# A change to a kernel

A Trainium2 kernel in Tile for eight cores. Each change is traced through the code before it is run; then its result is given, and at the end why.

## The inputs

From the reference program:

~~~python
D_MODEL = 2048
BATCH = 1
SEQ = 256
DEPTH = 1
CHUNK = 64
Q_BLOCK = 128
FOX_HEADS = 8
FOX_HEAD_DIM = 128
FOX_WIDTH = FOX_HEADS * FOX_HEAD_DIM
HG_HEADS = 8
HG_KEY_DIM = 128
HG_VAL_DIM = 128
HG_KW = HG_HEADS * HG_KEY_DIM
HG_VW = HG_HEADS * HG_VAL_DIM
PEER_HEADS = 8
PEER_NKEYS = 128
PEER_EXPERTS = PEER_NKEYS * PEER_NKEYS
PEER_DKEY = 256
PEER_HALF = PEER_DKEY // 2
PEER_TOPK = 16
PEER_TOK_BLOCK = 128
EPS = 1e-6
SPLIT_SIZES = (FOX_WIDTH, FOX_WIDTH, FOX_WIDTH, FOX_HEADS,
               HG_KW, HG_KW, HG_VW, HG_VW,
               D_MODEL, D_MODEL)
N_IN = sum(SPLIT_SIZES)
kernel_name = "fox_hgrn2_peer_gated_hybrid"
_drawn_inputs = setup_float32
def setup_float32(seed: int = 0) -> dict:
    key = jax.random.key(0)
    ks = jax.random.split(key, 16)
    f32 = jnp.float32
    nrm = lambda k, shape, s: (jax.random.normal(k, shape, f32) * s)
    return {
        "x": nrm(ks[0], (BATCH, SEQ, D_MODEL), 1.0),
        "norm1_g": 1.0 + nrm(ks[1], (DEPTH, D_MODEL), 0.02),
        "w_in": nrm(ks[2], (DEPTH, D_MODEL, N_IN), D_MODEL ** -0.5),
        "fox_f_bias": 2.0 + nrm(ks[3], (DEPTH, FOX_HEADS), 0.1),
        "hg_lb_logits": nrm(ks[4], (DEPTH + 1, HG_KW), 0.1),
        "hg_norm_g": 1.0 + nrm(ks[5], (DEPTH, HG_VW), 0.02),
        "w_a_up": nrm(ks[6], (DEPTH, FOX_WIDTH, D_MODEL), FOX_WIDTH ** -0.5),
        "w_b_up": nrm(ks[7], (DEPTH, HG_VW, D_MODEL), HG_VW ** -0.5),
        "w_o": nrm(ks[8], (DEPTH, D_MODEL, D_MODEL), D_MODEL ** -0.5),
        "norm2_g": 1.0 + nrm(ks[9], (DEPTH, D_MODEL), 0.02),
        "peer_wq": nrm(ks[10], (DEPTH, D_MODEL, PEER_HEADS * PEER_DKEY), D_MODEL ** -0.5),
        "peer_keys": nrm(ks[11], (DEPTH, PEER_HEADS, 2, PEER_NKEYS, PEER_HALF), PEER_HALF ** -0.5),
        "peer_u": nrm(ks[12], (DEPTH, PEER_EXPERTS, D_MODEL), D_MODEL ** -0.5),
        "peer_v": nrm(ks[13], (DEPTH, PEER_EXPERTS, D_MODEL), (PEER_HEADS * PEER_TOPK) ** -0.5),
        "norm_f_g": 1.0 + nrm(ks[14], (D_MODEL,), 0.02),
    }
def setup_float32(seed=0):
    import zlib
    import numpy as np
    out = dict(_drawn_inputs(seed))
    spreads = {}
    factors = {'norm1_g': 4.518,
     'fox_f_bias': 3.882,
     'hg_lb_logits': 8.0,
     'hg_norm_g': 21.357,
     'norm2_g': 64.0,
     'norm_f_g': 7.763}
    for name, (base, spread) in spreads.items():
        noise = np.random.default_rng([zlib.crc32(name.encode()), seed]).standard_normal(out[name].shape)
        drawn = base * np.exp(spread * noise) if base else spread * noise
        out[name] = __import__('jax').numpy.asarray(drawn.astype(out[name].dtype))
    for name, factor in factors.items():
        out[name] = (out[name] * factor).astype(out[name].dtype)
    return out
def setup_inputs():
    return {k: jnp.asarray(v).astype(jnp.bfloat16) for k, v in setup_float32(0).items()}
~~~

## The kernel

This version passes the check below.

~~~python
from contextlib import ExitStack
import numpy as np
import ml_dtypes
import concourse.bass as bass
import concourse.tile as tile
from concourse import mybir
BF = mybir.dt.bfloat16
F32 = mybir.dt.float32
U8 = mybir.dt.uint8
U32 = mybir.dt.uint32
ALU = mybir.AluOpType
AF = mybir.ActivationFunctionType
AX = mybir.AxisListType
RG = [list(range(8))]
EPS = 1e-6
NEG = -1.0e30
S4, S8 = 24, 7
ALL = ("core_a", "core_b", "hbm")
def input_shard_spec():
    return {
        "hg_lb_logits": (None, ALL),
        "hg_norm_g": (None, ALL),
        "fox_f_bias": (None, ALL),
        "w_a_up": (None, None, ALL),
        "w_b_up": (None, None, ALL),
        "w_o": (None, None, ALL),
        "norm2_g": (None, ALL),
        "peer_wq": (None, None, ALL),
        "peer_keys": (None, ALL, None, None, None),
        "peer_u": (None, ALL, None),
        "peer_v": (None, ALL, None),
    }
def _tables():
    idx = np.arange(128)
    ident = np.eye(128)
    sel = np.zeros((128, 64))
    sel[idx, idx % 16] = 1
    sel[idx, 32 + 16 + idx % 16] = 1
    cm = np.where(idx[None] <= idx[:, None], 0.0, NEG)
    tri = (idx[:, None] <= idx[None]).astype(np.float32)
    cb = np.concatenate([ident, np.tile(idx[None], (128, 1)), cm, tri, sel], axis=1).astype(ml_dtypes.bfloat16)
    s, t = idx[:, None], idx[None]
    ms = []
    for h in (64, 32, 16, 8):
        same = s // (2 * h) == t // (2 * h)
        ms.append(same & (s % (2 * h) < h) & (t % (2 * h) >= h))
    ms.append((s // 8 == t // 8) & (s <= t))
    cu = np.concatenate(ms, axis=1).astype(np.uint8)
    return cb, cu
def kernel(tc, ins, outs):
    E = mybir.EngineType
    with tc.manual_schedule(engines={E.PE, E.Activation, E.DVE, E.SP, E.Pool}):
        _body(tc, ins, outs)
def _body(tc, ins, outs):
    nc = tc.nc
    cb_np, cu_np = _tables()
    cb_d = nc.inline_tensor(cb_np, name="tab_cb")
    cu_d = nc.inline_tensor(cu_np, name="tab_cu")
    V, S, G, T = nc.vector, nc.scalar, nc.gpsimd, nc.tensor
    class Exchange:
        def __init__(self, dests):
            self.cm = tc.collective(replica_groups=RG, shared_outs=[d for d in dests], sems=len(dests))
            self.cc = self.cm.__enter__()
            self.n = 0
        def send(self, o, i, kind, pat, sizes=None):
            sem = self.cc.sems[self.n]
            self.n += 1
            inc = self.cc.remote_dma_broadcast_einops(o, i, remote_sem=sem, sizes=sizes, **{kind: pat})
            return sem, inc, o
        def wait(self, h):
            self.cc.wait_inc(h[0], h[1], acquire=[h[2]])
        def close(self):
            self.cm.__exit__(None, None, None)
    with ExitStack() as top:
        const = top.enter_context(tc.sbuf_pool(name="const", bufs=1))
        psum = top.enter_context(tc.psum_pool(name="psum", bufs=1))
        long = top.enter_context(tc.sbuf_pool(name="long", bufs=1))
        big = top.enter_context(tc.sbuf_pool(name="big", bufs=1))
        nbig = [0]
        def slot(shape, dt=BF, tag="s4", bufs=S4):
            nbig[0] += 1
            return big.tile(shape, dt, name=f"{tag}_{nbig[0]}", tag=tag, bufs=bufs)
        def s8(shape, dt=BF):
            return slot(shape, dt, "s8", S8)
        nps = [0]
        def ps(shape, dt=F32, tag="ps", bufs=6):
            nps[0] += 1
            return psum.tile(shape, dt, name=f"ps{nps[0]}", tag=tag, bufs=bufs)
        epa = ExitStack()
        pa = epa.enter_context(tc.sbuf_pool(name="pa", bufs=1, side="right"))
        cb = const.tile([128, 576], BF, name="cb")
        cu = pa.tile([128, 5, 128], U8, name="cu")
        ident, iota, cmask = (cb[:, i * 128 : i * 128 + 128] for i in range(3))
        sel = [cb[:, 512:544], cb[:, 544:576]]
        loads = []
        def ld(out, in_, win=0, after=None):
            h = nc.sync.dma_start(out=out, in_=in_)
            for name in ([loads[-win]] if win else []) + ([after.ins.name] if after is not None else []):
                tc.add_manual_dep(
                    h.ins, name,
                    mybir.DependencyInfo(mybir.DependencyClass.Sync, mybir.DependencyReason.DATA),
                    reason="bounds the loads in flight",
                )
            loads.append(h.ins.name)
        xn = s8([128, 2, 2048])
        x0 = ins["x"][0]
        ld(cb[:], cb_d[:, :])
        ld(xn[:, 0, :], x0[0:128, :])
        g1n = pa.tile([16, 128], BF, name="g1n")
        S.dma_start(out=g1n[:], in_=ins["norm1_g"][0].rearrange("(k p) -> k p", p=128))
        ld(xn[:, 1, :], x0[128:256, :])
        lbl = pa.tile([128, 2], BF, name="lbl")
        S.dma_start(out=lbl[:], in_=ins["hg_lb_logits"][:, :].rearrange("l k -> k l"))
        fb = pa.tile([128, 1], BF, name="fb")
        S.dma_start(out=fb[:], in_=ins["fox_f_bias"][:, :].to_broadcast([128, 1]))
        pid = nc.sync.partition_id()
        w0 = ins["w_in"][0].rearrange("(k p) n -> p k n", p=128)
        W = {}
        def wload(name, off, stride, n, win=0):
            t = slot([128, 16, n]) if n == 128 else s8([128, 16, n])
            for h in range(1 if n < 256 else 2):
                ks = slice(0, 16) if n < 256 else slice(h * 8, h * 8 + 8)
                ld(t[:, ks, :], w0[:, ks, bass.ds(pid * stride + off, n)], win=win)
            W[name] = t
        wload("hf", 3080 + 1024, 128, 128)
        wload("hq", 3080, 128, 128)
        wload("ga", 7176, 256, 256)
        wfv = pa.tile([128, 16, 129], BF, name="w_fv")
        ld(wfv[:, :, 0:128], w0[:, :, bass.ds(pid * 128 + 2048, 128)])
        ld(wfv[:, :, 128:129], w0[:, :, bass.ds(pid + 3072, 1)])
        wload("fq", 0, 128, 128)
        wload("fk", 1024, 128, 128)
        ld(cu[:].rearrange("p a b -> p (a b)"), cu_d[:, :])
        wload("hi", 3080 + 2048, 128, 128)
        gbc = pa.tile([128, 128], BF, name="gbc")
        ld(gbc[:], ins["hg_norm_g"][:, :].to_broadcast([128, 128]))
        wload("hg", 3080 + 3072, 128, 128)
        wload("gb", 9224, 256, 256, 2)
        wa = slot([128, 8, 256])
        ld(wa[:], ins["w_a_up"][0].rearrange("(k p) n -> p k n", p=128), win=2)
        wb = slot([128, 8, 256])
        ld(wb[:], ins["w_b_up"][0].rearrange("(k p) n -> p k n", p=128), win=2)
        u0 = ins["peer_u"][0]
        v0 = ins["peer_v"][0]
        UN = {}
        PT = (1, 2, 3)
        def uload(i, after=None):
            UN[i] = slot([128, 2048])
            u = u0[i * 128 : i * 128 + 128, :]
            if i not in PT:
                uv = u.rearrange("(m j) (a f) -> a j m f", m=4, a=4)
                for a in range(4):
                    ld(
                        UN[i][a * 32 : a * 32 + 32, :].rearrange("p (m f) -> p m f", m=4), uv[a],
                        win=0 if after is not None else 8, after=after if a == 0 else None,
                    )
            else:
                ld(UN[i][:], u, win=5 if i == 1 else 2, after=after)
        UT = {}
        def uhalf(i, g, act):
            if g == 0:
                UT[i] = slot([128, 16, 128])
            tp = ps([128, 8, 128], BF, tag="tr", bufs=2)
            un = UN[i][:].rearrange("p (q k) -> p k q", k=16)
            for k in range(8):
                T.transpose(tp[:, k, :], un[:, g * 8 + k], ident)
            if act:
                S.copy(UT[i][:, g * 8 : g * 8 + 8, :], tp[:])
            else:
                V.tensor_copy(UT[i][:, g * 8 : g * 8 + 8, :], tp[:])
        def ublocks(i):
            UT[i] = slot([128, 8, 128, 2])
            V.transpose(
                UT[i][:].rearrange("p k j s -> p (k j s)").bitcast(U32).rearrange("p (k m j) -> p m k j", k=8, m=4),
                UN[i][:].bitcast(U32).rearrange("p (m q k) -> p m k q", m=4, k=8),
            )
        def ut(i, k):
            return UT[i][:, k, :] if i in PT else UT[i][:, k // 2, :, k % 2]
        xo = long.tile([128, 2, 256], BF, name="xo")
        g2 = long.tile([128, 2], BF, name="g2")
        kn = long.tile([128, 2, 128], BF, name="kn")
        oaA = slot([128, 8, 256])
        obA = slot([128, 8, 256])
        mgA = [slot([128, 8, 256]) for _ in range(2)]
        hiA = [slot([128, 8, 256]) for _ in range(2)]
        ssA = long.tile([8, 256], F32, name="ssA")
        x1A = long.tile([128, 8, 64], BF, name="x1A")
        X1 = Exchange([oaA[:], obA[:], mgA[0][:], mgA[1][:], hiA[0][:], hiA[1][:], ssA[:], x1A[:]])
        neghalf = const.tile([128, 2], F32, name="neghalf")
        G.memset(neghalf[:], -0.5)
        onesf = const.tile([128, 128], F32, name="onesf")
        G.memset(onesf[:], 1.0)
        ones = const.tile([128, 1], BF, name="ones")
        G.memset(ones[:], 1.0)
        one_t = pa.tile([128, 256], F32, name="one_t")
        G.memset(one_t[:], 1.0)
        AT = pa.tile([128, 3, 128], BF, name="AT")
        G.memset(AT[:], 0.0)
        identf = const.tile([128, 128], F32, name="identf")
        G.tensor_copy(identf[:], ident)
        trif = pa.tile([128, 128], F32, name="trif")
        G.tensor_copy(trif[:], cb[:, 384:512])
        ident2 = const.tile([128, 128], BF, name="ident2")
        iota8 = const.tile([128, 128, 8], BF, name="iota8")
        S.preload_act_table_set("sigmoid_and_others")
        junk = slot([128, 2048])
        ss1 = pa.tile([128, 2], F32, name="ss1")
        for tt in range(2):
            S.activation(junk[:], xn[:, tt, :], AF.Square, accum_out=ss1[:, tt : tt + 1])
        g1p = ps([128, 16], BF)
        g1T = pa.tile([128, 16], F32, name="g1T")
        hT = s8([128, 16, 256])
        ms1 = pa.tile([128, 2], F32, name="ms1")
        rstd = pa.tile([128, 2], F32, name="rstd")
        for tt in range(2):
            for g in range(2):
                xp = ps([128, 8, 128], BF)
                for kk in range(8):
                    k = g * 8 + kk
                    T.transpose(xp[:, kk, :], xn[:, tt, k * 128 : k * 128 + 128], ident)
                if tt + g == 0:
                    T.transpose(g1p[:], g1n[:], ident[:16, :16])
                    V.tensor_copy(g1T[:], g1p[:])
                if tt + g == 2:
                    V.tensor_scalar(ms1[:], ss1[:], 1.0 / 2048, EPS, ALU.mult, ALU.add)
                V.tensor_tensor(
                    hT[:, g * 8 : g * 8 + 8, tt * 128 : tt * 128 + 128],
                    xp[:],
                    g1T[:, g * 8 : g * 8 + 8].unsqueeze(2).to_broadcast([128, 8, 128]),
                    ALU.mult,
                )
        G.tensor_tensor(rstd[:], ms1[:], neghalf[:], ALU.pow)
        lbd = pa.tile([128, 1], F32, name="lbd")
        V.tensor_tensor(lbd[:], lbl[:, 0:1], lbl[:, 1:2], ALU.subtract)
        lb = pa.tile([128, 1], F32, name="lb")
        S.activation(lb[:], lbd[:], AF.Sigmoid)
        oml = pa.tile([128, 1], F32, name="oml")
        V.tensor_scalar(oml[:], lb[:], -1.0, 1.0, ALU.mult, ALU.add)
        noml = pa.tile([128, 1], F32, name="noml")
        V.tensor_scalar(noml[:], lb[:], 1.0, None, ALU.subtract)
        fbf = pa.tile([128, 1], F32, name="fbf")
        V.tensor_copy(fbf[:], fb[:])
        def z_cols(w, c0=0):
            p = ps([128, 256])
            for k in range(16):
                T.matmul(p[:], lhsT=w[:, k, c0 : c0 + 128], rhs=hT[:, k, :], start=k == 0, stop=k == 15)
            return p
        def z_rows(w, n):
            p = ps([128, 2, n])
            for tt in range(2):
                for k in range(16):
                    T.matmul(
                        p[:, tt, :], lhsT=hT[:, k, tt * 128 : tt * 128 + 128], rhs=w[:, k, :n],
                        start=k == 0, stop=k == 15,
                    )
            return p
        phf = ps([128, 256])
        rstdh = pa.tile([128, 2], F32, name="rstdh")
        dg = pa.tile([128, 2, 128], F32, name="dg")
        rbp = ps([128, 256])
        for k in range(16):
            T.matmul(phf[:], lhsT=W["hf"][:, k, :], rhs=hT[:, k, :], start=k == 0, stop=k == 15)
            if k == 11:
                for tt in range(2):
                    G.tensor_scalar(dg[:, tt, :], identf[:], rstd[:, tt : tt + 1], None, ALU.mult)
                    T.matmul(
                        rbp[:, tt * 128 : tt * 128 + 128], lhsT=onesf[:], rhs=dg[:, tt, :], start=True, stop=True
                    )
        rbc = pa.tile([128, 256], F32, name="rbc")
        V.tensor_copy(rbc[:], rbp[:])
        zhf = pa.tile([128, 256], F32, name="zhf")
        V.tensor_tensor(zhf[:], phf[:], rbc[:], ALU.mult)
        sgf = pa.tile([128, 256], F32, name="sgf")
        S.activation(sgf[:], zhf[:], AF.Sigmoid)
        V.tensor_scalar(rstdh[:], rstd[:], 0.5, None, ALU.mult)
        G.tensor_scalar(ident2[:], ident, 2.0, None, ALU.mult)
        fg = pa.tile([128, 256], F32, name="fg")
        V.tensor_scalar(fg[:], sgf[:], oml[:], lb[:], ALU.mult, ALU.add)
        kin = pa.tile([128, 256], F32, name="kin")
        V.tensor_scalar(kin[:], sgf[:], noml[:], oml[:], ALU.mult, ALU.add)
        p = z_cols(W["hq"])
        zhq = pa.tile([128, 256], F32, name="zhq")
        V.tensor_tensor(zhq[:], p[:], rbc[:], ALU.mult)
        sgq = pa.tile([128, 256], F32, name="sgq")
        S.activation(sgq[:], zhq[:], AF.Sigmoid)
        S.preload_act_table_set("natural_log_exp_and_others")
        logf = pa.tile([128, 256], F32, name="logf")
        S.activation(logf[:], fg[:], AF.Ln)
        b = pa.tile([128, 256], F32, name="b")
        V.tensor_tensor_scan(b[:], one_t[:], logf[:], 0.0, ALU.mult, ALU.add)
        th = {}
        def gate_z(nme, ct):
            if nme not in th:
                th[nme] = (
                    slot([128, 2, 256], F32, "s2", 4),
                    slot([128, 2, 256], F32, "s2", 4),
                )
            p = z_cols(W[nme], ct * 128)
            V.tensor_tensor(th[nme][0][:, ct, :], p[:], rbc[:], ALU.mult)
        def gate_t(nme, ct):
            z, t = th[nme]
            S.activation(t[:, ct, :], z[:, ct, :], AF.Tanh, scale=0.5)
        gate_z("ga", 0)
        gate_z("ga", 1)
        pfv = z_rows(wfv, 129)
        zf = pa.tile([128, 2], F32, name="zf")
        V.tensor_tensor(zf[:], pfv[:, :, 128], rstd[:], ALU.mult)
        V.tensor_scalar(zf[:], zf[:], fbf[:], None, ALU.add)
        az = pa.tile([128, 2], F32, name="az")
        S.activation(az[:], zf[:], AF.Abs)
        S.activation(az[:], az[:], AF.Exp, scale=-1.0)
        S.activation(az[:], az[:], AF.Ln, bias=1.0)
        zneg = pa.tile([128, 2], F32, name="zneg")
        V.tensor_scalar(zneg[:], zf[:], -1.0, 0.0, ALU.mult, ALU.max)
        qin = pa.tile([128, 256], F32, name="qin")
        G.tensor_tensor(qin[:], zhq[:], sgq[:], ALU.mult)
        G.tensor_copy(iota8[:], iota.unsqueeze(2).to_broadcast([128, 128, 8]))
        fv = pa.tile([128, 2, 128], BF, name="fv")
        for tt in range(2):
            S.activation(fv[:, tt, :], pfv[:, tt, 0:128], AF.Copy, scale=rstd[:, tt : tt + 1])
        nlf = pa.tile([128, 2], F32, name="nlf")
        nlb = pa.tile([128, 2, 128], F32, name="nlb")
        LV = (128, 64, 32, 16, 8)
        DE = s8([128, 7, 256], F32)
        EE = s8([128, 7, 256], F32)
        XX = slot([128, 7, 256])
        def blk(ap, h):
            return ap.rearrange("p (n s h) -> p n s h", s=2, h=h)
        b8 = b[:].rearrange("p (n h) -> p n h", h=8)
        mid8 = b8[:, :, 3:4].to_broadcast([128, 32, 8])
        for li, h in enumerate(LV):
            bb = blk(b[:], h)
            dd = blk(DE[:, li, :], h)
            nb = 128 // h
            mid = bb[:, :, 0, h - 1 : h].to_broadcast([128, nb, h])
            V.tensor_tensor(dd[:, :, 1, :], bb[:, :, 1, :], mid, ALU.subtract)
            V.tensor_tensor(dd[:, :, 0, :], mid, bb[:, :, 0, :], ALU.subtract)
            if li == 0:
                V.tensor_tensor(nlf[:], zneg[:], az[:], ALU.add)
                for tt in range(2):
                    G.tensor_scalar(nlb[:, tt, :], onesf[:], nlf[:, tt : tt + 1], None, ALU.mult)
            if li in (1, 3):
                S.activation(EE[:, li - 1 : li + 1, :], DE[:, li - 1 : li + 1, :], AF.Exp)
        S.activation(EE[:, 4, :], DE[:, 4, :], AF.Exp)
        G.tensor_tensor(DE[:, 5, :].rearrange("p (n h) -> p n h", h=8), b8, mid8, ALU.subtract)
        G.tensor_tensor(DE[:, 6, :].rearrange("p (n h) -> p n h", h=8), mid8, b8, ALU.subtract)
        V.tensor_scalar(DE[:, 5:7, :], DE[:, 5:7, :], 80.0, None, ALU.min)
        S.activation(EE[:, 5:7, :], DE[:, 5:7, :], AF.Exp)
        S.preload_act_table_set("exp_and_others")
        p = z_cols(W["fq"])
        qT = pa.tile([128, 256], BF, name="qT")
        V.tensor_tensor(qT[:], p[:], rbc[:], ALU.mult)
        p = z_cols(W["fk"])
        for li, h in enumerate(LV):
            ee, xx = blk(EE[:, li, :], h), blk(XX[:, li, :], h)
            V.tensor_tensor(xx[:, :, 1, :], ee[:, :, 1, :], blk(qin[:], h)[:, :, 1, :], ALU.mult)
            V.tensor_tensor(xx[:, :, 0, :], ee[:, :, 0, :], blk(kin[:], h)[:, :, 0, :], ALU.mult)
        G.tensor_tensor(XX[:, 5, :], EE[:, 5, :], qin[:], ALU.mult)
        G.tensor_tensor(XX[:, 6, :], EE[:, 6, :], kin[:], ALU.mult)
        kT = pa.tile([128, 256], BF, name="kT")
        V.scalar_tensor_tensor(kT[:], p[:], 128.0**-0.5, rbc[:], ALU.mult, ALU.mult)
        SP = ps([128, 384])
        T.matmul(SP[:, 0:128], lhsT=ident, rhs=cmask, start=True, stop=False)
        T.matmul(SP[:, 256:384], lhsT=ident, rhs=cmask, start=False, stop=False)
        for o in (0, 128):
            T.matmul(SP[:, o : o + 128], lhsT=nlb[:, 0, :], rhs=trif[:], start=False, stop=False)
        T.matmul(SP[:, 256:384], lhsT=nlb[:, 0, :], rhs=onesf[:], start=False, stop=False)
        T.matmul(SP[:, 256:384], lhsT=nlb[:, 1, :], rhs=trif[:], start=False, stop=False)
        T.matmul(SP[:, 0:128], lhsT=qT[:, 0:128], rhs=kT[:, 0:128], start=False, stop=False)
        T.matmul(SP[:, 128:384], lhsT=qT[:, 128:256], rhs=kT[:], start=False, stop=True)
        pl0 = ps([128, 3, 128])
        T.matmul(pl0[:, 2, :], lhsT=XX[:, 0, 0:128], rhs=XX[:, 0, 128:256], start=True, stop=True)
        pls = [ps([128, 2, 2, 128]) for _ in range(2)]
        for m in range(5):
            lk, lq = (m + 1, m + 1) if m < 4 else (6, 5)
            for tt in range(2):
                c = slice(tt * 128, tt * 128 + 128)
                T.matmul(
                    pl0[:, tt, :] if m == 4 else pls[m // 2][:, m % 2, tt, :],
                    lhsT=XX[:, lk, c], rhs=XX[:, lq, c], start=True, stop=True,
                )
        phi = z_rows(W["hi"], 128)
        spv = [SP[:, 0:128], SP[:, 128:384]]
        pes, lss, nms = {}, {}, {}
        for tt in (1, 0):
            n = 128 * (tt + 1)
            nm = pa.tile([128, 1], F32, name=f"nm{tt}")
            V.tensor_reduce(nm[:], spv[tt], axis=AX.X, op=ALU.max, negate=True)
            pes[tt] = pa.tile([128, 256], F32, name=f"pe{tt}")
            lss[tt] = pa.tile([128, 1], F32, name=f"ls{tt}")
            S.activation(pes[tt][:, :n], spv[tt], AF.Exp, bias=nm[:], accum_out=lss[tt][:])
        def score(m):
            V.copy_predicated(AT[:, 0:2, :], cu[:, m, :].unsqueeze(1).to_broadcast([128, 2, 128]), pl0[:, 0:2, :] if m == 4 else pls[m // 2][:, m % 2])
        score(0)
        score(1)
        for tt in (1, 0):
            n = 128 * (tt + 1)
            rl = pa.tile([128, 1], F32, name=f"rl{tt}")
            V.reciprocal(rl[:], lss[tt][:])
            nms[tt] = pa.tile([128, 256], BF, name=f"pn{tt}")
            V.tensor_scalar(nms[tt][:, :n], pes[tt][:, :n], rl[:], None, ALU.mult)
        score(2)
        score(3)
        pT = pa.tile([128, 3, 128], BF, name="pT")
        ptp = ps([128, 3, 128], BF, tag="tr", bufs=2)
        for tt in (1, 0):
            for kt in range(tt + 1):
                T.transpose(ptp[:, tt + kt, :], nms[tt][:, kt * 128 : kt * 128 + 128], ident)
        V.tensor_copy(pT[:], ptp[:])
        score(4)
        V.tensor_copy(AT[:, 2, :], pl0[:, 2, :])
        hv = pa.tile([128, 2, 128], BF, name="hv")
        for tt in range(2):
            V.tensor_scalar(hv[:, tt, :], phi[:, tt, :], rstd[:, tt : tt + 1], None, ALU.mult)
        def z_hg(tt):
            p = ps([128, 128])
            for k in range(16):
                T.matmul(
                    p[:], lhsT=hT[:, k, tt * 128 : tt * 128 + 128], rhs=W["hg"][:, k, :],
                    start=k == 0, stop=k == 15,
                )
            return p
        phg = [z_hg(0)]
        oa_p = ps([128, 256])
        T.matmul(oa_p[:, :128], lhsT=fv[:, 0, :], rhs=pT[:, 0, :], start=True, stop=True)
        T.matmul(oa_p[:, 128:], lhsT=fv[:, 0, :], rhs=pT[:, 1, :], start=True, stop=False)
        T.matmul(oa_p[:, 128:], lhsT=fv[:, 1, :], rhs=pT[:, 2, :], start=False, stop=True)
        oa = pa.tile([128, 256], BF, name="oa")
        S.copy(oa[:], oa_p[:])
        h_oa = X1.send(oaA[:], oa[:], "repeat", "R p f -> S p R f")
        phg.append(z_hg(1))
        thg = pa.tile([128, 2, 128], F32, name="thg")
        zg = pa.tile([128, 2, 128], F32, name="zg")
        gs = pa.tile([128, 2, 128], F32, name="gs")
        for tt in range(2):
            S.activation(thg[:, tt, :], phg[tt][:], AF.Tanh, scale=rstdh[:, tt : tt + 1])
            V.scalar_tensor_tensor(zg[:, tt, :], phg[tt][:], rstdh[:, tt : tt + 1], gbc[:], ALU.mult, ALU.mult)
        po = ps([128, 2, 128])
        T.matmul(po[:, 0, :], lhsT=AT[:, 0, :], rhs=hv[:, 0, :], start=True, stop=True)
        T.matmul(po[:, 1, :], lhsT=AT[:, 2, :], rhs=hv[:, 0, :], start=True, stop=False)
        T.matmul(po[:, 1, :], lhsT=AT[:, 1, :], rhs=hv[:, 1, :], start=False, stop=True)
        sso = pa.tile([128, 2], F32, name="sso")
        for tt in range(2):
            S.activation(junk[:, :128], po[:, tt, :], AF.Square, accum_out=sso[:, tt : tt + 1])
        V.tensor_scalar(sso[:], sso[:], 1.0 / 128, EPS, ALU.mult, ALU.add)
        ro = pa.tile([128, 2], F32, name="ro")
        G.tensor_tensor(ro[:], sso[:], neghalf[:], ALU.pow)
        ob = pa.tile([128, 2, 128], BF, name="ob")
        obp = ps([128, 256], BF, tag="tr", bufs=2)
        for tt in range(2):
            V.scalar_tensor_tensor(gs[:, tt, :], thg[:, tt, :], 1.0, zg[:, tt, :], ALU.add, ALU.mult)
            V.scalar_tensor_tensor(ob[:, tt, :], po[:, tt, :], ro[:, tt : tt + 1], gs[:, tt, :], ALU.mult, ALU.mult)
        gate_t("ga", 0)
        gate_t("ga", 1)
        gate_z("gb", 0)
        gate_t("gb", 0)
        for tt in range(2):
            T.transpose(obp[:, tt * 128 : tt * 128 + 128], ob[:, tt, :], ident)
        obT = pa.tile([128, 256], BF, name="obT")
        ob_done = V.tensor_copy(obT[:], obp[:])
        wo = s8([128, 16, 256])
        wov = ins["w_o"][0].rearrange("(k p) n -> p k n", p=128)
        ld(wo[:, 0:8, :], wov[:, 0:16:2, :], after=ob_done)
        ld(wo[:, 8:16, :], wov[:, 1:16:2, :])
        ld(xo[:], x0.rearrange("(t p) d -> p t d", p=128)[:, :, bass.ds(pid * 256, 256)])
        ld(g2[:], ins["norm2_g"][0].rearrange("(p k) -> p k", k=2))
        ld(kn[:], ins["peer_keys"][0, 0].rearrange("c n d -> n c d"))
        h_ob = X1.send(obA[:], obT[:], "repeat", "R p f -> S p R f")
        gate_z("gb", 1)
        gate_t("gb", 1)
        X1.wait(h_oa)
        X1.wait(h_ob)
        def up(w, oA, ct):
            p = ps([128, 256])
            for r in range(8):
                T.matmul(
                    p[:], lhsT=w[:, r, ct * 128 : ct * 128 + 128], rhs=oA[:, r, :],
                    start=r == 0, stop=r == 7,
                )
            return p
        h_mg, m1 = [], []
        for ct in range(2):
            m1.append(pa.tile([128, 256], F32, name=f"m1{ct}"))
            p = up(wa, oaA, ct)
            V.scalar_tensor_tensor(m1[ct][:], th["ga"][1][:, ct, :], 1.0, p[:], ALU.add, ALU.mult)
        for ct in range(2):
            m2 = pa.tile([128, 256], F32, name=f"m2{ct}")
            p = up(wb, obA, ct)
            V.scalar_tensor_tensor(m2[:], th["gb"][1][:, ct, :], 1.0, p[:], ALU.add, ALU.mult)
            mg = pa.tile([128, 256], BF, name=f"mg{ct}")
            mg_done = V.tensor_tensor(mg[:], m1[ct][:], m2[:], ALU.add)
            h_mg.append(X1.send(mgA[ct][:], mg[:], "repeat", "R p f -> S p R f"))
        epa.close()
        for h in h_mg:
            X1.wait(h)
        g2h = long.tile([128, 2], F32, name="g2h")
        V.tensor_scalar(g2h[:], g2[:], 0.5, None, ALU.mult)
        wq = s8([128, 16, 256])
        wqv = ins["peer_wq"][0].rearrange("(p k) n -> p k n", k=16)
        for h in range(2):
            ld(wq[h * 64 : h * 64 + 64], wqv[h * 64 : h * 64 + 64], after=mg_done if h == 0 else None)
        pb = top.enter_context(tc.sbuf_pool(name="pb", bufs=1, side="right", reuse_waits="tile"))
        x1s = pb.tile([128, 8, 64], BF, name="x1s")
        sq = pb.tile([128, 2, 256], BF, name="sq")
        px, h_hi = [ps([128, 256]) for _ in range(2)], []
        def residual(dt):
            for tt in range(2):
                T.matmul(
                    px[dt][:, tt * 128 : tt * 128 + 128], lhsT=xo[:, tt, dt:256:2], rhs=ident2[:],
                    start=False, stop=False,
                )
        def wo_part(dt, ct):
            for r in range(8):
                T.matmul(
                    px[dt][:], lhsT=wo[:, ct * 8 + r, dt:256:2], rhs=mgA[ct][:, r, :],
                    start=ct == 0 and r == 0, stop=ct == 1 and r == 7,
                )
        def x1_out(dt):
            hi = pb.tile([128, 256], BF, name=f"hi{dt}")
            hi_done = V.tensor_scalar(hi[:], px[dt][:], g2h[:, dt : dt + 1], None, ALU.mult)
            S.activation(sq[:, dt, :], px[dt][:], AF.Square, scale=0.5)
            h_hi.append(X1.send(hiA[dt][:], hi[:], "repeat", "R (i k) f -> S (R i) k f", {"k": 8}))
            V.tensor_scalar(
                x1s[:].rearrange("p s (d t r) -> p d t s r", d=2, t=2)[:, dt],
                px[dt][:].rearrange("p (t s r) -> p t s r", t=2, s=8),
                0.5, None, ALU.mult,
            )
            return hi_done
        wo_part(0, 0)
        wo_part(1, 0)
        residual(0)
        residual(1)
        wo_part(0, 1)
        x1_out(0)
        wo_part(1, 1)
        hi_done = x1_out(1)
        for i in range(8):
            uload(i, after=hi_done if i == 0 else None)
        ssp = ps([1, 256])
        for dt in range(2):
            T.matmul(ssp[:], lhsT=ones[:], rhs=sq[:, dt, :], start=dt == 0, stop=dt == 1)
        ssr = pb.tile([1, 256], F32, name="ssr")
        S.copy(ssr[:], ssp[:])
        h_ss = X1.send(ssA[:], ssr[:], "repeat", "R p f -> S (R p) f")
        h_x1 = X1.send(x1A[:], x1s[:], "rearrange", "R p S f -> S p R f")
        for h in (*h_hi, h_ss, h_x1):
            X1.wait(h)
        X1.close()
        kTk = long.tile([128, 2, 128], BF, name="kTk")
        kp = ps([128, 2, 128], BF)
        for c in range(2):
            T.transpose(kp[:, c, :], kn[:, c, :], ident)
        V.tensor_copy(kTk[:], kp[:])
        qh = pb.tile([128, 2, 256], BF, name="qh")
        ql = pb.tile([128, 2, 256], BF, name="ql")
        pq = [ps([128, 256]) for _ in range(2)]
        for dt in range(2):
            for c in range(2):
                for k in range(dt, 16, 2):
                    T.matmul(
                        pq[c][:], lhsT=wq[:, k, c * 128 : c * 128 + 128], rhs=hiA[dt][:, k // 2, :],
                        start=k == 0, stop=k == 15,
                    )
        for c in range(2):
            S.copy(qh[:, c, :], pq[c][:])
            if c == 0:
                ublocks(0)
            V.tensor_tensor(ql[:, c, :], pq[c][:], qh[:, c, :], ALU.subtract)
        for i in range(8, 16):
            uload(i)
        gf = pb.tile([32, 2048], BF, name="gf")
        ld(gf[:], ins["norm_f_g"][None, :].to_broadcast([32, 2048]))
        Vt = {}
        def vload(i, h):
            if h == 0:
                Vt[i] = slot([128, 2048])
            c = slice(h * 1024, h * 1024 + 1024)
            ld(Vt[i][:, c], v0[i * 128 : i * 128 + 128, c], win=3)
        for i in range(3):
            vload(i, 0)
        rt = pb.tile([128, 96], BF, name="rt")
        GR = s8([128, 2, 8, 256])
        Gr = [GR[:, t] for t in range(2)]
        FO = s8([128, 2, 2048])
        rcv = [pb.tile([128, 2, 512], BF, name=f"rcv{dc}") for dc in range(3)]
        rl0 = pb.tile([128, 512], BF, name="rl0")
        rl1 = [pb.tile([128, 256], BF, name=f"rl1{h}") for h in range(2)]
        rfA = pb.tile([128, 2, 1], F32, name="rfA")
        X2 = Exchange(
            [rt[:], Gr[0], Gr[1]]
            + [rcv[dc][:].rearrange("p a b -> p (a b)") for dc in range(3)]
            + [rl0[:], rl1[0][:], rl1[1][:]]
            + [FO[:, :, c : c + 256] for c in range(0, 2048, 256)]
            + [rfA[:]]
        )
        r2tp = ps([128, 2])
        for tt in range(2):
            T.matmul(r2tp[:, tt : tt + 1], lhsT=ssA[:, tt * 128 : tt * 128 + 128], rhs=onesf[:8, 0:1], start=True, stop=True)
        r2t = pb.tile([128, 2], F32, name="r2t")
        V.tensor_scalar(r2t[:], r2tp[:], 1.0 / 2048, EPS, ALU.mult, ALU.add)
        G.tensor_tensor(r2t[:], r2t[:], neghalf[:], ALU.pow)
        sps = []
        for tt in range(2):
            tsl = slice(tt * 128, tt * 128 + 128)
            sp = ps([128, 2, 128])
            for c in range(2):
                T.matmul(sp[:, c, :], lhsT=qh[:, c, tsl], rhs=kTk[:, c, :], start=True, stop=False)
                T.matmul(sp[:, c, :], lhsT=ql[:, c, tsl], rhs=kTk[:, c, :], start=False, stop=True)
            sps.append(sp)
        d2 = pb.tile([128, 2, 128], F32, name="d2")
        for tt in range(2):
            G.tensor_scalar(d2[:, tt, :], identf[:], r2t[:, tt : tt + 1], None, ALU.mult)
        r2b = pb.tile([128, 256], F32, name="r2b")
        rsrc = pb.tile([16, 8, 96], BF, name="rsrc")
        R = [dict() for _ in range(2)]
        def rt_tile(name, shape, dt=F32):
            for tt in range(2):
                R[tt][name] = pb.tile(shape, dt, name=f"{name}{tt}")
        rt_tile("sc", [128, 2, 128])
        rt_tile("mx", [128, 2, 16])
        rt_tile("mi", [128, 2, 16], U32)
        rt_tile("s2", [128, 2, 128])
        rt_tile("mif", [128, 2, 16], BF)
        rt_tile("cand", [128, 16, 16])
        rt_tile("bv", [128, 16])
        rt_tile("pos", [128, 16], U32)
        rt_tile("cd2", [128, 256])
        rt_tile("ab", [128, 2, 16], U32)
        rt_tile("abf", [128, 2, 16], BF)
        rt_tile("nm", [128, 1])
        rt_tile("ge", [128, 16])
        rt_tile("gl", [128, 1])
        rt_tile("pk", [128, 3, 16], BF)
        rt_tile("oh0", [128, 16, 16], BF)
        rt_tile("oh1", [128, 16, 16], BF)
        def route():
            V.tensor_copy(R[0]["sc"][:], sps[0][:])
            S.copy(R[1]["sc"][:], sps[1][:])
            cc = [(tt, c) for tt in range(2) for c in range(2)]
            for tt, c in cc:
                V.max(R[tt]["mx"][:, c, 0:8], R[tt]["sc"][:, c, :])
            for tt, c in cc:
                V.match_replace(R[tt]["s2"][:, c, :], R[tt]["mx"][:, c, 0:8], R[tt]["sc"][:, c, :], -3.0e38)
            for tt, c in cc:
                V.max(R[tt]["mx"][:, c, 8:16], R[tt]["s2"][:, c, :])
            for tt in range(2):
                V.tensor_tensor(
                    R[tt]["cand"][:],
                    R[tt]["mx"][:, 0, :].unsqueeze(2).to_broadcast([128, 16, 16]),
                    R[tt]["mx"][:, 1, :].unsqueeze(1).to_broadcast([128, 16, 16]),
                    ALU.add,
                )
            cf2 = [R[tt]["cand"][:].rearrange("p a b -> p (a b)") for tt in range(2)]
            yield
            for tt in range(2):
                V.max(R[tt]["bv"][:, 0:8], cf2[tt])
            for tt in range(2):
                V.match_replace(R[tt]["cd2"][:], R[tt]["bv"][:, 0:8], cf2[tt], -3.0e38)
            for tt in range(2):
                V.max(R[tt]["bv"][:, 8:16], R[tt]["cd2"][:])
            for tt in range(2):
                V.tensor_scalar(R[tt]["nm"][:], R[tt]["bv"][:, 0:1], r2t[:, tt : tt + 1], -1.0, ALU.mult, ALU.mult)
            yield
            for tt in range(2):
                V.max_index(R[tt]["pos"][:, 0:8], R[tt]["bv"][:, 0:8], cf2[tt])
                V.max_index(R[tt]["pos"][:, 8:16], R[tt]["bv"][:, 8:16], R[tt]["cd2"][:])
            for tt in range(2):
                r = R[tt]
                V.tensor_single_scalar(r["ab"][:, 0, :], r["pos"][:], 4, ALU.logical_shift_right)
                V.tensor_single_scalar(r["ab"][:, 1, :], r["pos"][:], 15, ALU.bitwise_and)
                V.tensor_copy(r["abf"][:], r["ab"][:])
            def places(c, e):
                for tt in range(2):
                    e.tensor_tensor(
                        R[tt][f"oh{c}"][:],
                        iota[:, :16].unsqueeze(1).to_broadcast([128, 16, 16]),
                        R[tt]["abf"][:, c, :].unsqueeze(2).to_broadcast([128, 16, 16]),
                        ALU.is_equal,
                    )
            def picked(c, tt, e):
                oh = R[tt][f"oh{c}"]
                e.tensor_tensor(oh[:], oh[:], R[tt]["mif"][:, c, :].unsqueeze(1).to_broadcast([128, 16, 16]), ALU.mult)
            def indices(c, tt):
                with nc.allow_low_precision(reason="integers up to 127"):
                    V.tensor_reduce(R[tt]["pk"][:, c, :], R[tt][f"oh{c}"][:], axis=AX.X, op=ALU.add)
            places(1, V)
            for tt in range(2):
                r = R[tt]
                S.activation(
                    r["ge"][:], r["bv"][:], AF.Exp, bias=r["nm"][:], scale=r2t[:, tt : tt + 1], accum_out=r["gl"][:]
                )
            yield
            for tt, c in cc:
                V.max_index(R[tt]["mi"][:, c, 0:8], R[tt]["mx"][:, c, 0:8], R[tt]["sc"][:, c, :])
                V.max_index(R[tt]["mi"][:, c, 8:16], R[tt]["mx"][:, c, 8:16], R[tt]["s2"][:, c, :])
                if c == 1:
                    V.tensor_copy(R[tt]["mif"][:], R[tt]["mi"][:])
                    picked(1, tt, G)
                    V.reciprocal(R[tt]["gl"][:], R[tt]["gl"][:])
                    S.activation(R[tt]["pk"][:, 2, :], R[tt]["ge"][:], AF.Copy, scale=R[tt]["gl"][:])
            places(0, V)
            for tt in range(2):
                picked(0, tt, V)
            for tt in range(2):
                indices(0, tt)
            for tt in range(2):
                indices(1, tt)
            yield
            for tt in range(2):
                rp = ps([16, 3, 128], BF)
                for j in range(3):
                    T.transpose(rp[:, j, :], R[tt]["pk"][:, j, :], ident)
                (V.tensor_copy if tt == 0 else S.copy)(
                    rsrc[:].rearrange("p s (j t r) -> p t j s r", j=3, t=2)[:, tt],
                    rp[:].rearrange("p j (s r) -> p j s r", s=8),
                )
            X2.wait(X2.send(rt[:], rsrc[:], "rearrange", "R p S f -> S (R p) f"))
            yield
            OJ = s8([128, 4, 128, 8])
            OI = s8([128, 4, 128, 8])
            Gs = s8([128, 2, 8, 256])
            def bc(j, q):
                return rt[:, j * 32 + q * 8 : j * 32 + q * 8 + 8].unsqueeze(1).to_broadcast([128, 128, 8])
            def onehot(t, j, q):
                V.tensor_tensor(t[:, q], iota8[:], bc(j, q), ALU.is_equal)
            def weigh(q, e):
                e.tensor_tensor(OI[:, q], OI[:, q], bc(2, q), ALU.mult)
            def gates(h):
                gsv = Gs[:, h].rearrange("p s (i r) -> p r s i", r=16)
                for g in range(4):
                    gp = ps([128, 4, 128])
                    for j in range(4):
                        t = h * 16 + g * 4 + j
                        T.matmul(
                            gp[:, j, :], lhsT=OJ[:, t // 8, :, t % 8], rhs=OI[:, t // 8, :, t % 8],
                            start=True, stop=True,
                        )
                    S.copy(gsv[:, g * 4 : g * 4 + 4].rearrange("p t s i -> p t (s i)"), gp[:])
                X2.wait(X2.send(Gr[h], Gs[:, h], "rearrange", "R p S f -> S p R f"))
            for q in range(2):
                onehot(OJ, 1, q)
                onehot(OI, 0, q)
                weigh(q, V)
            yield
            onehot(OI, 0, 2)
            weigh(2, G)
            yield
            gates(0)
            yield
            onehot(OI, 0, 3)
            weigh(3, G)
            yield
            onehot(OJ, 1, 2)
            yield
            onehot(OJ, 1, 3)
            yield
            gates(1)
            yield
        steps = route()
        H = s8([128, 16, 256])
        hz = {}
        def hid(i, ks):
            i2, ii = divmod(i, 2)
            if i not in hz:
                hz[i] = hz[i - 1] if ii else ps([128, 2, 256])
            p = hz[i]
            for k in ks:
                T.matmul(
                    p[:, ii, :], lhsT=ut(i, k), rhs=hiA[k % 2][:, k // 2, :],
                    start=k == 0, stop=k == 15,
                )
        zs = {}
        def hid_scale(i2):
            zs[i2] = slot([128, 2, 256], F32, "s2", 4)
            r2v = r2b[:].unsqueeze(1).to_broadcast([128, 2, 256])
            if i2 < 6:
                S.copy(zs[i2][:], hz[i2 * 2][:])
                G.tensor_tensor(zs[i2][:], zs[i2][:], r2v, ALU.mult)
            else:
                V.tensor_tensor(zs[i2][:], hz[i2 * 2][:], r2v, ALU.mult)
        def hid_act(i2):
            S.activation(H[:, i2 * 2 : i2 * 2 + 2, :], zs[i2][:], AF.Gelu_apprx_tanh)
        A = s8([128, 16, 256])
        hv5 = H[:].rearrange("p i (t q r) -> p t i q r", t=2, q=8)
        av5 = A[:].rearrange("p i (t q r) -> p t i q r", t=2, q=8)
        def gate(t, i0, n):
            isl = slice(i0, i0 + n)
            grv = Gr[t].rearrange("p q (i r) -> p i q r", r=16)
            V.tensor_tensor(av5[:, t, isl], hv5[:, t, isl], grv[:, isl], ALU.mult)
        def step():
            next(steps, None)
        mid = {5: [None], 9: [None], 13: [None]}
        plan = {
            0: [None, 4], 1: [None, 5], 2: [None], 5: [6, 7, 8, 9], 6: [None, 10, 11], 7: [None, 12], 9: [None, 13],
            10: [None, 14], 11: [None, 15],
        }
        def run_plan(qs):
            for q in qs:
                if q is None:
                    step()
                else:
                    ublocks(q)
        step()
        for i in range(16):
            if i + 1 in PT:
                uhalf(i + 1, 0, True)
            hid(i, range(8))
            if i + 1 in PT:
                uhalf(i + 1, 1, True)
            run_plan(mid.get(i, ()))
            hid(i, range(8, 16))
            if i == 0:
                r2p = ps([128, 256])
                for tt in range(2):
                    T.matmul(
                        r2p[:, tt * 128 : tt * 128 + 128], lhsT=onesf[:], rhs=d2[:, tt, :], start=True, stop=True
                    )
                S.copy(r2b[:], r2p[:])
            if i + 3 < 16:
                vload(i + 3, 0)
            if i >= 13:
                for j in range((i - 13) * 6, min(16, (i - 13) * 6 + 6)):
                    vload(j, 1)
            run_plan(plan.get(i, ()))
            if i % 2 == 1:
                hid_scale(i // 2)
                if i >= 3:
                    hid_act(i // 2 - 1)
            if i == 13:
                gate(0, 0, 4)
                gate(0, 4, 4)
            if i == 14:
                gate(0, 8, 4)
                gate(1, 0, 4)
                gate(1, 4, 4)
        hid_act(7)
        for _ in steps:
            pass
        gate(0, 12, 2)
        gate(0, 14, 2)
        gate(1, 8, 4)
        gate(1, 12, 4)
        ssf = pb.tile([32, 8], F32, name="ssf")
        fj = pb.tile([32, 256], BF, name="fj")
        rf = pb.tile([32, 1], F32, name="rf")
        def resid(dc):
            pp = [ps([32, 256]) for _ in range(2)]
            for h in range(2):
                for dt in range(2):
                    T.matmul(
                        pp[h][:].rearrange("p (c d) -> p d c", d=2)[:, dt],
                        lhsT=x1A[:, dc * 2 + h, dt * 32 : dt * 32 + 32], rhs=ident, start=dt == 0, stop=False,
                    )
            return pp
        def vpart(tt, c0, n):
            p = ps([128, n])
            for i in range(16):
                T.matmul(
                    p[:], lhsT=A[:, i, tt * 128 : tt * 128 + 128], rhs=Vt[i][:, c0 : c0 + n],
                    start=i == 0, stop=i == 15,
                )
            return p
        def total(pp, h, tt, src):
            T.matmul(pp[h][:], lhsT=sel[tt], rhs=src, start=False, stop=tt == 1)
        def norm_out(pp, dc, hs):
            fins = {h: slot([32, 256], BF, "fin", 4) for h in hs}
            def square(h):
                S.activation(fj[:], pp[h][:], AF.Square, accum_out=ssf[:, dc * 2 + h : dc * 2 + h + 1])
            def scale(h):
                V.tensor_tensor(fins[h][:], pp[h][:], gf[:, dc * 512 + h * 256 : dc * 512 + h * 256 + 256], ALU.mult)
            if len(hs) == 2:
                square(0)
                scale(1)
                square(1)
                scale(0)
            else:
                square(hs[0])
                scale(hs[0])
            for h in hs:
                c = dc * 512 + h * 256
                done.append(
                    X2.send(FO[:, :, c : c + 256], fins[h][:], "repeat", "R (t p) f -> S (R p) t f", {"t": 2})
                )
        def a2a(dst, src):
            X2.wait(X2.send(dst, src, "rearrange", "R (S p) f -> S (R p) f"))
        done = []
        def finish(dc):
            pp = resid(dc)
            for h in range(2):
                for t2 in range(2):
                    total(pp, h, t2, rcv[dc][:, t2, h * 256 : h * 256 + 256])
            norm_out(pp, dc, (0, 1))
        snd = [slot([128, 2, 512], BF, "s2", 4) for _ in range(3)]
        for tt, dc in ((0, 0), (0, 1), (1, 0), (1, 1), (0, 2), (1, 2)):
            p = vpart(tt, dc * 512, 512)
            if tt == 0:
                V.tensor_copy(snd[dc][:, tt, :], p[:])
            else:
                S.copy(snd[dc][:, tt, :], p[:])
                a2a(rcv[dc][:].rearrange("p a b -> p (a b)"), snd[dc][:].rearrange("p a b -> p (a b)"))
            if dc == 2:
                finish(tt)
        s0 = slot([128, 2, 512], BF, "s2", 4)
        p = vpart(0, 1536, 512)
        V.tensor_copy(s0[:, 0, :], p[:])
        finish(2)
        a2a(rl0[:], s0[:, 0, :])
        pp = resid(3)
        p = vpart(1, 1536, 256)
        V.tensor_copy(s0[:, 1, 0:256], p[:])
        a2a(rl1[0][:], s0[:, 1, 0:256])
        p = vpart(1, 1792, 256)
        V.tensor_copy(s0[:, 1, 256:512], p[:])
        a2a(rl1[1][:], s0[:, 1, 256:512])
        for h in range(2):
            total(pp, h, 0, rl0[:, h * 256 : h * 256 + 256])
        for h in range(2):
            total(pp, h, 1, rl1[h][:])
            norm_out(pp, 3, (h,))
        V.tensor_reduce(rf[:], ssf[:], axis=AX.X, op=ALU.add)
        V.tensor_scalar(rf[:], rf[:], 1.0 / 2048, EPS, ALU.mult, ALU.add)
        G.tensor_tensor(rf[:], rf[:], neghalf[:32, :1], ALU.pow)
        done.append(X2.send(rfA[:], rf[:], "repeat", "R (t p) f -> S (R p) t f", {"t": 2}))
        for h in done:
            X2.wait(h)
        X2.close()
        ov = outs[0][0].rearrange("(t p) d -> p t d", p=128)
        OO = s8([128, 2, 2048])
        for tt in range(2):
            for h in range(2):
                c = slice(h * 1024, h * 1024 + 1024)
                if tt + h < 2:
                    V.tensor_scalar(OO[:, tt, c], FO[:, tt, c], rfA[:, tt, :], None, ALU.mult)
                else:
                    S.activation(OO[:, tt, c], FO[:, tt, c], AF.Copy, scale=rfA[:, tt, :])
                nc.sync.dma_start(out=ov[:, tt, c], in_=OO[:, tt, c])
~~~

## The check

Each version is built for the chip and then run in the instruction-level simulator with its race detector on. The run must end, and the outputs must be finite and agree with the reference within bounds. A version can fail by a data race, a semaphore race, a deadlock, NaN or inf, wrong values, a read of memory that it has not written, or a refusal by the build. The simulator fills memory that was never written with NaN and refuses most reads of bytes that still belong to an earlier tile. Tile gives a tile its slot at its first write; tiles of one tag take their slots in the order in which the code first writes them, while other ready work may be reordered; a deadlock over slots is found when the kernel is built.

## Change 1, to the kernel above

~~~diff
--- before.py
+++ after.py
@@ -143,7 +143,7 @@
         u0 = ins["peer_u"][0]
         v0 = ins["peer_v"][0]
         UN = {}
-        PT = (1, 2, 3)
+        PT = (1, 2)
         def uload(i, after=None):
             UN[i] = slot([128, 2048])
             u = u0[i * 128 : i * 128 + 128, :]
@@ -490,6 +490,9 @@
             mg = pa.tile([128, 256], BF, name=f"mg{ct}")
             mg_done = V.tensor_tensor(mg[:], m1[ct][:], m2[:], ALU.add)
             h_mg.append(X1.send(mgA[ct][:], mg[:], "repeat", "R p f -> S p R f"))
+        warm = ps([128, 256])
+        for k in range(6):
+            T.matmul(warm[:], lhsT=hT[:, k, 0:128], rhs=hT[:, k, :], start=True, stop=True)
         epa.close()
         for h in h_mg:
             X1.wait(h)
@@ -698,6 +701,7 @@
                     picked(1, tt, G)
                     V.reciprocal(R[tt]["gl"][:], R[tt]["gl"][:])
                     S.activation(R[tt]["pk"][:, 2, :], R[tt]["ge"][:], AF.Copy, scale=R[tt]["gl"][:])
+            yield
             places(0, V)
             for tt in range(2):
                 picked(0, tt, V)
@@ -742,14 +746,13 @@
                 onehot(OI, 0, q)
                 weigh(q, V)
             yield
+            gates(0)
+            yield
             onehot(OI, 0, 2)
             weigh(2, G)
             yield
-            gates(0)
-            yield
             onehot(OI, 0, 3)
             weigh(3, G)
-            yield
             onehot(OJ, 1, 2)
             yield
             onehot(OJ, 1, 3)
@@ -789,10 +792,10 @@
             V.tensor_tensor(av5[:, t, isl], hv5[:, t, isl], grv[:, isl], ALU.mult)
         def step():
             next(steps, None)
-        mid = {5: [None], 9: [None], 13: [None]}
+        mid = {8: [None], 12: [None]}
         plan = {
-            0: [None, 4], 1: [None, 5], 2: [None], 5: [6, 7, 8, 9], 6: [None, 10, 11], 7: [None, 12], 9: [None, 13],
-            10: [None, 14], 11: [None, 15],
+            0: [3, None, 4], 1: [None, 5, 6], 2: [None], 3: [7, 8], 4: [None], 8: [9, 10, 11, 12], 9: [None, 13, 14],
+            12: [None, 15], 13: [None], 14: [None], 15: [None],
         }
         def run_plan(qs):
             for q in qs:
@@ -831,13 +834,13 @@
                 gate(0, 4, 4)
             if i == 14:
                 gate(0, 8, 4)
-                gate(1, 0, 4)
-                gate(1, 4, 4)
         hid_act(7)
         for _ in steps:
             pass
         gate(0, 12, 2)
         gate(0, 14, 2)
+        gate(1, 0, 4)
+        gate(1, 4, 4)
         gate(1, 8, 4)
         gate(1, 12, 4)
         ssf = pb.tile([32, 8], F32, name="ssf")
~~~

### Trace

1. The hunks, in order.
 - `PT = (1, 2)`: block 3 changes its load form, its transposer and its `ut` view. This touches `UN[3]`, `UT[3]` (tag s4, 24 slots), and drops two uses of tag tr.
 - `warm`: one new PSUM tile, tag ps (6 bufs), with six matmuls that read `hT` (tag s8).
 - A new `yield` between the `mi` part and `places(0, V)`.
 - `gates(0)` moves ahead of `onehot(OI, 0, 2)`, and the yield after `weigh(3, G)` goes.
 - `mid` and `plan` are rewritten: step positions and `ublocks` positions.
 - `gate(1, 0, 4)` and `gate(1, 4, 4)` move from i = 14 to after the loop.

2. Is block 3 consistent in every place that tests `PT`? `uload(3)` takes the `i not in PT` arm: four DMAs, `UN[i][a * 32 : a * 32 + 32, :]`, a = 0..3, which fill all 128 partitions. `ut(3, k)` returns `UT[i][:, k // 2, :, k % 2]`, the layout that `ublocks` allocates, `[128, 8, 128, 2]`. The loop tests `i + 1 in PT`, so at i = 2 no `uhalf(3, ...)` runs. `ublocks(3)` is listed at `plan[0]`. The form matches that of blocks 0 and 4 onward, so values stay in place.

3. Does the window index reach a real load? For `UN[3]`, `win=8` means `loads[-8]`. The last eight entries before it are two `wq` loads, four of `UN[0]`, one each of `UN[1]` and `UN[2]`, so the first names the first `wq` half. Every edge points backward in the code; no cycle arises.

4. Is `UT[i]` written before `hid(i)` for every i? `ublocks(0)` is before the loop; 1 and 2 come by `uhalf` at i = 0 and 1; 3 and 4 at plan 0; 5 and 6 at plan 1; 7 and 8 at plan 3; 9 to 12 at plan 8; 13 and 14 at plan 9; 15 at plan 12. Each of 0..15 occurs once, ahead of its use. In particular `hid(9, ...)` follows plan 8.

5. Can tag s4 run out of its 24 slots? First writes up to `UN[7]`: six `W`, `wa`, `wb`, `junk`, `XX`, six exchange buffers, eight `UN`: exactly 24, as before. At the loop's start the live tiles are `hiA` 2, `UN[1..15]` 15, `UT[0]`, `Vt[0..2]` 3: 21.
 - i = 0: `UT[1]` gives 22, `UN[1]` ends 21, `UT[0]` ends 20, `vload(3, 0)` 21; `ublocks(3)` reaches 22 and returns to 21, and so does `ublocks(4)`.
 - i = 1: 22, 21, 20, then `vload(4, 0)` 21, then blocks 5 and 6, each 22 then 21.
 - i = 3: 20, 21, then blocks 7 and 8 peak at 22.
 - i = 7: `hiA` 2, `UN[9..15]` 7, `UT[8]`, `Vt[0..10]` 11: 21.
 - i = 8: 20, 21, then four blocks, each 22 then 21.
 - i = 12: `hiA` 2, `UN[15]`, `UT[13..14]`, `Vt` 16: 21; `ublocks(15)` 22.
 The peak is 22, and each release precedes in code the write that might need it. No slot deadlock follows.

6. Is `warm` legal and harmless? Output is `[128, 256]` fp32, 1 KiB, within one 2 KiB bank; operands are 128 by 128 and 128 by 256 bf16. Every one of the six has `start=True`, so each overwrites, and the data is never read. The bits it leaves could matter to a later tile in that bank: the Trainium skill's PSUM page states that a `first_mm` matmul clears the bits of its whole bank and quadrants. The next tiles there, such as `px`, begin with `start=ct == 0 and r == 0` over all 128 partitions, before `residual` adds with `start=False`. `SP`, with its mixed starts, is earlier. Clean.

7. Does `warm` hold a PSUM slot too long, or a stale `hT`? At that point the `up` results are consumed by DVE instructions already in code, so a ps slot comes free. `hT` is written in full before `z_cols`. The s8 first writes before `warm` are `xn`, `ga`, `gb`, `hT`, `DE`, `EE`, `wo`: seven for seven slots, so none has taken over `hT`. `wq` is the eighth, later in code, with `xn`, `ga` and others free by then. A longer life of `hT` only delays a reuse; nothing before `warm` on TensorE waits for `wq`.

8. Which step runs where now? The parts are: 1 scores, 2 `bv`, 3 `pos` and `places(1)`, 4 `mi`, 5 `places(0)` and `indices`, 6 `rsrc` send, 7 one-hots of q 0 and 1, 8 `gates(0)`, 9 `OI` 2, 10 `OI` 3 and `OJ` 2, 11 `OJ` 3, 12 `gates(1)`. Calls: before the loop 1; i = 0, 1, 2, 4 give 2, 3, 4, 5; mid 8 gives 6; plan 9 gives 7; mid 12 gives 8; plan 12, 13, 14, 15 give 9, 10, 11, 12. The trailing `for _ in steps` only exhausts the generator.

9. Does `gates(0)` need what now comes after it? With h = 0, t runs from 0 to 15, so `t // 8` is 0 or 1; both `OJ` and `OI` for q 0, 1 are written, and `OI` is weighed, in part 7. `gates(1)` uses q 2 and 3, complete in parts 9 to 11. The later writes of q 2 and 3 touch other columns than TensorE reads. `weigh(2, G)` has all operands in SBUF (`OI`, `rt`), legal for GpSimd.

10. Does the new yield separate a producer from its consumer wrongly? `picked(1, tt, G)` stays in part 4, `indices(1, tt)` in part 5; `pk` row 2 is written in part 4, rows 0 and 1 in part 5, the transposes in part 6. Order holds.

11. Are `Gr` and `H` ready at each `gate`? At i = 13, `gate(0, 0..7)` follows `gates(0)` and its wait at i = 12. `H` 0..7 came from `hid_act(0..3)`. At i = 14 `gate(0, 8, 4)` needs `hid_act(5)`, run at i = 13 (13 // 2 - 1 = 5). The pair on `Gr[1]` would be too early at i = 14, since `gates(1)` now runs at i = 15; it was moved behind it. Column ranges of `A` for t = 1: 0–3, 4–7, 8–11, 12–15, complete before `vpart`.

12. Do the exchange semaphores still pair? `send` takes `sems[self.n]` in code order: rt, `Gr[0]`, `Gr[1]`, then `rcv[0]` and `rcv[1]`, as the destination list has them. Each wait follows its own send, and all cores run the same code, so no core waits before sending.

13. s8 late count: `GR`, `FO`, `H` at i = 3, `OJ`, `OI` at i = 9, `Gs` at i = 12, `A` at i = 13: seven live, seven slots, `wo` and `wq` long finished. PSUM at mid 12: one `hz` tile plus four `gp`: five of six. At mid 8: `hz` plus two `rp`.

14. Weighing: no fault was met. The riskiest new access is `gate(1, 0, 4)` against the later `gates(1)`; `12: [None, 15], 13: [None], 14: [None], 15: [None]` puts that send and wait inside the loop, and the moved lines stand after it. The slot peak of 22 closes the other main doubt. The forecast is a pass.

Verdict before the run: it passes the check (chance of passing: 89 in 100).

### Result

The version passed the check.

## Why change 1 passed

A near version read memory that it had not written, or went out of bounds:

~~~text
concourse.bass_interp.WorkerFailure: Worker process crashed during simulation: 4 (exit code 1), 7 (exit code 1)
Worker 4 raised RuntimeError: Attempt to read data for sbuf tensor s8_49_938 (id: 141) accessed memory that's potentially conflicting with
- s8_4_129 (line 82, id: 14)
(The other workers' errors are in this exception's `raised`, and on stderr.)
~~~

From that version to this one:

~~~diff
--- before.py
+++ after.py
@@ -835,6 +835,4 @@
             if i == 14:
                 gate(0, 8, 4)
-                gate(1, 0, 4)
-                gate(1, 4, 4)
         hid_act(7)
         for _ in steps:
@@ -842,4 +840,6 @@
         gate(0, 12, 2)
         gate(0, 14, 2)
+        gate(1, 0, 4)
+        gate(1, 4, 4)
         gate(1, 8, 4)
         gate(1, 12, 4)
~~~

The easiest break is `gate`, which reads `Gr[t]`, a tile that peers fill. `Gr[1]` has one writer, `X2.send(Gr[h], Gs[:, h], ...)` inside `gates(1)`, and of the reads of `Gr[1]` its `X2.wait` makes only those wait that come later in the code. After the change `gates(1)` is the twelfth part of `route()`, taken by `15: [None]` in `plan`, so a read of `Gr[1]` at i = 14 stands ahead of both send and wait. Rule, from the settled facts on `wait_inc`: of the accesses of the acquired buffer, only the later ones are held. The passing version places `gate(1, 0, 4)` and `gate(1, 4, 4)` after `for _ in steps:`.

The near version differs only in leaving those two calls under `if i == 14:`. Counting the `slot` calls in code order makes `s8_49` the tile `GR` and `s8_4` the tile `W["ga"]`. Its message therefore says that a read of `GR` met bytes still belonging to `W["ga"]`; it is the `Gr[1]` half, since the two calls that differ read only `Gr[1]`, and `Gr[0]` is filled by `gates(0)` at i = 12. Before the change the calls at i = 14 were safe: `gates(1)` was taken at i = 13, by `13: [None]` in `mid`.

The trace in hindsight. Step 11 decided it: it set `gates(1)` at i = 15 and named the `Gr[1]` reads at i = 14 as too early, which is the near version's fault. Recounts agree: twelve parts and twelve calls in step 8; 24 first writes, 21 tiles live and a peak of 22 in step 5; seven s8 tiles in steps 7 and 13; `loads[-8]` as the first `wq` half in step 3; each block prepared once in step 4. The result settles, for the simulator, the slot and PSUM questions of steps 5, 7 and 13. No run on a chip is shown.

To carry over. When a generator's parts are moved to later loop trips, recount which trip now issues each send and its `wait_inc`, and check that every reader of the received buffer stands after both in the code.
